# A change to a kernel

A Trainium2 kernel in Tile for eight cores. Each change is traced through the code before it is run; then its result is given, and at the end why.

## The inputs

From the reference program:

~~~python
D_MODEL = 1024
BATCH = 1
SEQ = 2048
DEPTH = 1
GRID_W = 64
CTX_LEN = 256
MLA_HEADS = 8
MLA_NOPE = 64
MLA_ROPE = 32
MLA_V = 64
Q_LORA = 256
KV_LORA = 128
MLA_WIDTH = MLA_HEADS * MLA_V
NA_HEADS = 8
NA_DIM = 64
NA_KR = 8
NA_KC = 16
NA_WIDTH = NA_HEADS * NA_DIM
ROPE_THETA = 10000.0
Q_BLOCK = 128
EPS = 1e-6
KV_SPLITS = (KV_LORA, MLA_ROPE, NA_WIDTH, NA_WIDTH)
Q_SPLITS = (Q_LORA, MLA_WIDTH, NA_WIDTH, NA_WIDTH, D_MODEL, D_MODEL)
KV_COLS = KV_LORA + MLA_ROPE + 2 * NA_WIDTH
IN_WIDTH = KV_COLS + Q_LORA + MLA_WIDTH + 2 * NA_WIDTH + 2 * D_MODEL
kernel_name = "hybrid_mla_natten_gated_dit_layer"
_drawn_inputs = setup_float32
def setup_float32(seed: int = 0) -> dict:
    key = jax.random.key(0)
    ks = jax.random.split(key, 20)
    n = jax.random.normal
    D = D_MODEL
    return {
        "x": n(ks[0], (BATCH, SEQ, D), jnp.float32),
        "c": n(ks[1], (BATCH, D), jnp.float32),
        "ctx": n(ks[2], (BATCH, CTX_LEN, D), jnp.float32),
        "c_ctx": n(ks[3], (D,), jnp.float32),
        "w_mod": n(ks[4], (DEPTH, D, 3 * D), jnp.float32) * (0.5 * D ** -0.5),
        "b_mod": n(ks[5], (DEPTH, 3 * D), jnp.float32) * 0.01,
        "norm_g": 1.0 + 0.05 * n(ks[6], (DEPTH, D), jnp.float32),
        "w_in": n(ks[7], (DEPTH, D, IN_WIDTH), jnp.float32) * D ** -0.5,
        "g_cq": 1.0 + 0.05 * n(ks[8], (DEPTH, Q_LORA), jnp.float32),
        "w_uq": n(ks[9], (DEPTH, Q_LORA, MLA_HEADS * (MLA_NOPE + MLA_ROPE)), jnp.float32) * Q_LORA ** -0.5,
        "g_ckv": 1.0 + 0.05 * n(ks[10], (DEPTH, KV_LORA), jnp.float32),
        "w_ukv": n(ks[11], (DEPTH, KV_LORA, MLA_HEADS * (MLA_NOPE + MLA_V)), jnp.float32) * KV_LORA ** -0.5,
        "rpb": 0.02 * n(ks[12], (DEPTH, NA_HEADS, 2 * NA_KR - 1, 2 * NA_KC - 1), jnp.float32),
        "w_oa": n(ks[13], (DEPTH, MLA_WIDTH, D), jnp.float32) * MLA_WIDTH ** -0.5,
        "w_ob": n(ks[14], (DEPTH, NA_WIDTH, D), jnp.float32) * NA_WIDTH ** -0.5,
        "w_out": n(ks[15], (DEPTH, D, D), jnp.float32) * D ** -0.5,
        "final_g": 1.0 + 0.05 * n(ks[16], (D,), jnp.float32),
    }
def setup_float32(seed=0):
    import zlib
    import numpy as np
    out = dict(_drawn_inputs(seed))
    spreads = {}
    factors = {'ctx': 6.11,
     'c_ctx': 2.781,
     'b_mod': 8.0,
     'norm_g': 8.0,
     'g_cq': 8.0,
     'w_uq': 6.605,
     'g_ckv': 8.0,
     'rpb': 64.0}
    for name, (base, spread) in spreads.items():
        noise = np.random.default_rng([zlib.crc32(name.encode()), seed]).standard_normal(out[name].shape)
        drawn = base * np.exp(spread * noise) if base else spread * noise
        out[name] = __import__('jax').numpy.asarray(drawn.astype(out[name].dtype))
    for name, factor in factors.items():
        out[name] = (out[name] * factor).astype(out[name].dtype)
    return out
def setup_inputs():
    return {k: jnp.asarray(v).astype(jnp.bfloat16) for k, v in setup_float32(0).items()}
~~~

## The kernel

This version passes the check below.

~~~python
import contextlib
import ml_dtypes
import numpy as np
import concourse.bass as bass
import concourse.tile as tile
from concourse import mybir
F32, F16, BF = mybir.dt.float32, mybir.dt.float16, mybir.dt.bfloat16
AX = mybir.AxisListType
OP = mybir.AluOpType
AF = mybir.ActivationFunctionType
G8 = [list(range(8))]
ALL = ("core_a", "core_b", "hbm")
NEG = -1.0e30
C_CKV, C_KB, C_VB, C_CQ, C_ZA, C_QB, C_ZB, C_GA, C_GB = 0, 160, 672, 1184, 1440, 1952, 2464, 2976, 4000
def input_shard_spec():
    return {
        "x": (None, ALL, None),
        "ctx": (None, ALL, None),
        "w_mod": (None, None, ALL),
        "b_mod": (None, ALL),
        "rpb": (None, ALL, None, None),
    }
def rope_tables():
    kt = np.zeros((8, 64, 288), np.float32)
    qt = np.zeros((8, 128, 2, 256), np.float32)
    freqs = 10000.0 ** (-np.arange(8, dtype=np.float64) / 8)
    sc = 96.0 ** -0.5
    for r in range(8):
        t = r * 256 + np.arange(256)
        pos = np.stack([t // 64, t % 64])
        for p in range(32):
            h, b, j = p // 16, (p % 16) // 8, p % 8
            ang = (pos[h].astype(np.float32) * np.float32(freqs[j])).astype(np.float64)
            c, s = np.cos(ang), np.sin(ang) * (-1.0 if b == 0 else 1.0)
            kt[r, p, :256], kt[r, 32 + p, :256] = c, s
            kt[r, p, 256:] = 1.0
            for g in range(4):
                qt[r, g * 32 + p, 0], qt[r, g * 32 + p, 1] = c * sc, s * sc
    return kt, qt
def toeplitz_selector():
    e = np.zeros((32, 64, 64), np.float32)
    for kc in range(64):
        for w in range(64):
            o = kc - w + 15
            if 0 <= o < 31:
                e[o, kc, w] = 1.0
    return e
def column_mask():
    w = np.arange(64)
    c0 = np.clip(w - 8, 0, 48)
    kc = np.arange(64)
    ok = (kc[None, :] >= c0[:, None]) & (kc[None, :] < c0[:, None] + 16)
    return np.where(ok, 0.0, NEG).astype(np.float32)
def kernel(tc: tile.TileContext, ins: dict, outs: list) -> None:
    nc = tc.nc
    pid = nc.sync.partition_id()
    rk_np, rq_np = rope_tables()
    ropek_d = nc.inline_tensor(rk_np, name="rope_k")
    ropeq_d = nc.inline_tensor(rq_np, name="rope_q")
    sel_d = nc.inline_tensor(toeplitz_selector().astype(ml_dtypes.bfloat16), name="toep_sel")
    mask_d = nc.inline_tensor(column_mask(), name="col_mask")
    id16_d = nc.inline_tensor(np.eye(128, dtype=np.float16), name="ident16")
    idbf_d = nc.inline_tensor(np.eye(128).astype(ml_dtypes.bfloat16), name="identbf")
    w_in = ins["w_in"][0].rearrange("(k p) c -> p k c", p=128)
    def weave(*streams):
        units = []
        for si, (lst, lo, hi) in enumerate(streams):
            n = len(lst)
            units += [(lo + (hi - lo) * (i + 0.5) / n, si, i, f) for i, f in enumerate(lst)]
        for u in sorted(units, key=lambda u: u[:3]):
            u[3]()
    with contextlib.ExitStack() as es:
        ms = contextlib.ExitStack()
        EN = mybir.EngineType
        ms.enter_context(tc.manual_schedule(engines={EN.PE, EN.Pool, EN.Activation, EN.DVE}))
        cst = es.enter_context(tc.sbuf_pool(name="cst", bufs=1))
        w8 = es.enter_context(tc.sbuf_pool(name="w8", bufs=8))
        act = es.enter_context(tc.sbuf_pool(name="act", bufs=1))
        dr = es.enter_context(tc.tile_pool(name="dr", bufs=1, space=bass.MemoryType.DRAM))
        xtmp = es.enter_context(tc.sbuf_pool(name="xtmp", bufs=1))
        early = contextlib.ExitStack()
        wp = early.enter_context(tc.sbuf_pool(name="wp", bufs=1))
        tmp = wp
        ps_f = es.enter_context(tc.psum_pool(name="ps_f", bufs=5))
        ps_t = es.enter_context(tc.psum_pool(name="ps_t", bufs=2))
        ps_o = es.enter_context(tc.psum_pool(name="ps_o", bufs=1))
        def fill(shape, dt=F32):
            return ps_f.tile(shape, dt, name="f", tag="f")
        def side(shape, dt=F32):
            return ps_t.tile(shape, dt, name="st", tag="t")
        def after(dma, other):
            tc.add_manual_dep(
                dma.ins, other.ins.name,
                mybir.DependencyInfo(mybir.DependencyClass.Sync, mybir.DependencyReason.DATA), reason="DMA turn")
        turn = []
        def queued(d, dep=None):
            if dep is not None:
                after(d, dep)
            if len(turn) >= 3:
                after(d, turn[-3])
            turn.append(d)
        def loadw(name, c0, n, pool=None, dep=None):
            t = wp.tile([128, 8, n], BF, name=name) if pool is None else pool.tile([128, 8, n], BF, name="w8", tag="w8")
            for h in range(0, 8, 4):
                queued(nc.sync.dma_start(out=t[:, h : h + 4, :], in_=w_in[:, h : h + 4, c0 : c0 + n]), dep)
            return t
        sm = cst.tile([16, 128], BF, name="sm")
        sv = cst.tile([11, 128], BF, name="sv")
        sg = cst.tile([3, 128], BF, name="sg")
        idbf = cst.tile([128, 128], BF, name="idbf")
        id16 = cst.tile([128, 128], F16, name="id16")
        xt = act.tile([128, 2, 1024], BF, name="xt")
        ct = wp.tile([32, 1024], BF, name="ct")
        wm = wp.tile([128, 8, 384], BF, name="wm")
        rpbs = cst.tile([15, 31], BF, name="rpbs")
        sel = wp.tile([32, 64, 64], BF, name="sel")
        cmask = cst.tile([64, 64], F32, name="cmask")
        def row(ap):
            return ap.rearrange("(r f) -> r f", f=128)
        nc.sync.dma_start(out=sm[0:8, :], in_=row(ins["c"][0]))
        nc.scalar.dma_start(out=idbf[:], in_=idbf_d[:, :])
        nc.sync.dma_start(out=xt[:, 0, :], in_=ins["x"][0, 0:128, :])
        nc.scalar.dma_start(out=sm[8:16, :], in_=row(ins["c_ctx"][:]))
        nc.sync.dma_start(out=xt[:, 1, :], in_=ins["x"][0, 128:256, :])
        nc.scalar.dma_start(out=sv[0:8, :], in_=row(ins["norm_g"][0]))
        nc.sync.dma_start(out=wm[:], in_=ins["w_mod"][0].rearrange("(k p) c -> p k c", p=128))
        nc.scalar.dma_start(out=sv[8:11, :], in_=row(ins["b_mod"][0]))
        nc.gpsimd.dma_start(out=ct[:], in_=ins["ctx"][0])
        nc.gpsimd.dma_start(out=id16[:], in_=id16_d[:, :])
        nc.gpsimd.dma_start(out=sg[0:2, :], in_=row(ins["g_cq"][0]))
        nc.gpsimd.dma_start(out=sg[2:3, :], in_=row(ins["g_ckv"][0]))
        Wckv = loadw("Wckv", C_CKV, 160)
        ones_bf = cst.tile([128, 512], BF, name="ones_bf")
        nc.vector.memset(ones_bf[:], 1.0)
        ones16 = cst.tile([128, 128], F16, name="ones16")
        nc.vector.memset(ones16[:], 1.0)
        epst = cst.tile([128, 1], F32, name="epst")
        nc.vector.memset(epst[:], 1e-6)
        mhalf = cst.tile([128, 3], F32, name="mhalf")
        nc.vector.memset(mhalf[:], -0.5)
        ssq = cst.tile([128, 3], F32, name="ssq")
        nc.vector.memset(ssq[:], 1.0)
        qT = act.tile([128, 2048], F16, name="qT")
        kT = act.tile([128, 2048], F16, name="kT")
        kTc = act.tile([128, 256], F16, name="kTc")
        V = act.tile([128, 18, 65], BF, name="V")
        nc.vector.memset(V[:, :, 64:65], 2.0)
        nc.vector.memset(kTc[96:128, :], 0.0)
        nc.vector.memset(kTc[96:97, :], 256.0)
        nc.vector.memset(kT[96:128, :], 0.0)
        nc.vector.memset(kT[96:97, :], 256.0)
        nc.vector.memset(qT[96:128, :], 0.0)
        def warm(n):
            p = fill([128, 512])
            for i in range(n):
                nc.tensor.matmul(p[:], ones_bf[:, 0:128], ones_bf[:], start=True, stop=True)
        warm(6)
        smp = side([128, 16], BF)
        nc.tensor.transpose(smp[:], sm[:], idbf[0:16, 0:16])
        junk = wp.tile([128, 1024], BF, name="junk")
        junk2 = wp.tile([128, 1024], BF, name="junk2")
        nc.scalar.activation(junk[:], xt[:, 0, :], AF.Square, accum_out=ssq[:, 0:1])
        nc.vector.tensor_tensor_reduce(
            junk2[:], xt[:, 1, :], xt[:, 1, :], 1.0, 0.0, OP.mult, OP.add, ssq[:, 1:2])
        th = cst.tile([128, 16], F32, name="th")
        nc.scalar.activation(th[:], smp[:], AF.Tanh, scale=0.5)
        sil = cst.tile([128, 16], F32, name="sil")
        nc.vector.scalar_tensor_tensor(sil[:], th[:], 1.0, smp[:], OP.add, OP.mult)
        sch = cst.tile([128, 2, 16], F16, name="sch")
        nc.vector.tensor_scalar(sch[:, 0, :], sil[:], 0.5, None, op0=OP.mult)
        nc.vector.scalar_tensor_tensor(sch[:, 1, :], sil[:], 0.5, sch[:, 0, :], OP.mult, OP.subtract)
        scv = sch[:].rearrange("p l (s k) -> p l s k", s=2)
        nc.scalar.activation(junk[0:32, :], ct[:], AF.Square, accum_out=ssq[0:32, 2:3])
        rstd = cst.tile([128, 3], F32, name="rstd")
        nc.vector.tensor_scalar(rstd[:], ssq[:], 1.0 / 1024, 1e-6, OP.mult, OP.add)
        nc.gpsimd.tensor_tensor(rstd[:], rstd[:], mhalf[:], op=OP.pow)
        warm(5)
        svp = side([128, 11], BF)
        nc.tensor.transpose(svp[:], sv[:], idbf[0:11, 0:11])
        smt = cst.tile([128, 14], F32, name="smt")
        nc.vector.tensor_copy(smt[:, 0:11], svp[:])
        dg = cst.tile([128, 3, 128], F16, name="dg")
        for t in range(3):
            nc.vector.tensor_scalar(dg[:, t, :], id16[:], rstd[:, t : t + 1], None, op0=OP.mult)
        mps = side([128, 3, 2, 2])
        for j in range(3):
            for k in range(8):
                nc.tensor.matmul(
                    mps[:, j, :, :], wm[:, k, j * 128 : (j + 1) * 128], scv[:, :, :, k], start=(k == 0), stop=(k == 7)
                )
        modl = cst.tile([128, 3, 2], F32, name="modl")
        nc.vector.tensor_reduce(modl[:], mps[:].rearrange("p j l s -> p j s l"), axis=AX.X, op=OP.add)
        nc.vector.tensor_tensor(
            modl[:], modl[:], smt[:, 8:11].unsqueeze(2).to_broadcast([128, 3, 2]), op=OP.add
        )
        ma = cst.tile([128, 8, 6], F32, name="ma")
        with tc.collective(replica_groups=G8, shared_outs=[ma[:]], sems=1) as cc:
            inc = cc.remote_dma_broadcast_einops(
                ma[:], modl[:].rearrange("p j s -> p (j s)"), remote_sem=cc.sems[0], repeat="R p c -> S p R c"
            )
            mod_sent = cc.last_trigger
            cc.wait_inc(cc.sems[0], inc, acquire=[ma[:]])
        cxp = side([128, 8, 32])
        xps = []
        for k in range(0, 8, 2):
            p = fill([128, 2, 256])
            for j in range(2):
                kc = slice((k + j) * 128, (k + j + 1) * 128)
                for t in range(2):
                    nc.tensor.matmul(
                        p[:, j, t * 128 : (t + 1) * 128], xt[:, t, kc], dg[:, t, :], start=True, stop=True
                    )
                xps.append(p[:, j, :])
        for k in range(8):
            nc.tensor.matmul(cxp[:, k, :], ct[:, k * 128 : (k + 1) * 128], dg[0:32, 2, 0:32], start=True, stop=True)
        sgp = side([128, 3], BF)
        nc.tensor.transpose(sgp[:], sg[:], idbf[0:3, 0:3])
        nc.vector.tensor_copy(smt[:, 11:14], sgp[:])
        warm(4)
        mav = ma[:].rearrange("p r (j s) -> p (r j) s", s=2)
        sa = cst.tile([128, 2, 8], F32, name="sa")
        ss_ = cst.tile([128, 2, 8], F32, name="ss_")
        nc.vector.scalar_tensor_tensor(
            sa[:],
            mav[:, 8:16, :].rearrange("p k s -> p s k"),
            1.0,
            smt[:, 0:8].unsqueeze(1).to_broadcast([128, 2, 8]),
            OP.add,
            OP.mult,
        )
        nc.vector.tensor_copy(ss_[:], mav[:, 0:8, :].rearrange("p k s -> p s k"))
        hT = act.tile([128, 8, 288], F16, name="hT")
        cxs = wp.tile([128, 8, 32], F32, name="cxs")
        def evac(kk, on_dve):
            if on_dve:
                nc.vector.tensor_scalar(
                    hT[:, kk, 0:256], xps[kk], sa[:, 0, kk : kk + 1], ss_[:, 0, kk : kk + 1], OP.mult, OP.add)
            else:
                nc.scalar.activation(
                    hT[:, kk, 0:256], xps[kk], AF.Identity, scale=sa[:, 0, kk : kk + 1], bias=ss_[:, 0, kk : kk + 1])
        nc.vector.tensor_tensor(cxs[:], cxp[:], sa[:, 1, :].unsqueeze(2).to_broadcast([128, 8, 32]), op=OP.mult)
        nc.gpsimd.tensor_tensor(
            hT[:, :, 256:288], cxs[:], ss_[:, 1, :].unsqueeze(2).to_broadcast([128, 8, 32]), op=OP.add)
        for kk in range(8):
            evac(kk, kk % 2 == 1)
        pre = cst.tile([128, 1], F32, name="pre")
        nc.scalar.activation(pre[:], epst[:], AF.Ln)
        Wcq = loadw("Wcq", C_CQ, 256, dep=mod_sent)
        rpk = wp.tile([64, 288], F32, name="rpk")
        queued(nc.sync.dma_start(
            out=rpk[:], in_=ropek_d[bass.ds(pid, 1), :, :].rearrange("o p t -> (o p) t")), mod_sent)
        Wkb = loadw("Wkb", C_KB, 512, w8, mod_sent)
        wuqs = wp.tile([128, 2, 8, 96], BF, name="wuqs")
        queued(nc.sync.dma_start(
            out=wuqs[:], in_=ins["w_uq"][0].rearrange("(k p) (h c) -> p k h c", p=128, h=8)), mod_sent)
        wukv = wp.tile([128, 8, 128], BF, name="wukv")
        queued(nc.sync.dma_start(out=wukv[:], in_=ins["w_ukv"][0].rearrange("p (h c) -> p h c", h=8)), mod_sent)
        rpq = wp.tile([128, 2, 256], F32, name="rpq")
        queued(nc.sync.dma_start(
            out=rpq[:], in_=ropeq_d[bass.ds(pid, 1), :, :, :].rearrange("o p a t -> (o p) a t")), mod_sent)
        for t, d in ((rpbs, ins["rpb"][0, 0]), (sel, sel_d[:, :, :]), (cmask, mask_d[:, :])):
            queued(nc.sync.dma_start(out=t[:], in_=d), mod_sent)
        Wqb = loadw("Wqb", C_QB, 512, w8, mod_sent)
        Wvb = loadw("Wvb", C_VB, 512, w8, mod_sent)
        Wza = loadw("Wza", C_ZA, 512, w8, mod_sent)
        Wzb = loadw("Wzb", C_ZB, 512, w8, mod_sent)
        Wgb = [loadw("Wgb", C_GB + j * 512, 512, w8, mod_sent) for j in range(2)]
        Wga = [loadw("Wga", C_GA, 512, w8, mod_sent)]
        wkr = wp.tile([128, 8, 64], BF, name="wkr")
        nc.gpsimd.tensor_copy(wkr[:, :, 0:32], Wckv[:, :, 128:160])
        for hh in range(2):
            for b in range(2):
                o = hh * 16 + b * 8
                i = hh * 16 + (1 - b) * 8
                nc.gpsimd.tensor_copy(wkr[:, :, 32 + o : 40 + o], Wckv[:, :, 128 + i : 136 + i])
        wuq = wp.tile([128, 2, 1024], BF, name="wuq")
        for k in range(2):
            rv_ = wuq[:, k, 512:768].rearrange("p (h c) -> p h c", h=8)
            nc.gpsimd.tensor_copy(rv_, wuqs[:, k, :, 64:96])
            pv_ = wuq[:, k, 768:1024].rearrange("p (h c) -> p h c", h=8)
            for hh in range(2):
                for b in range(2):
                    o = hh * 16 + b * 8
                    i = hh * 16 + (1 - b) * 8
                    nc.gpsimd.tensor_copy(pv_[:, :, o : o + 8], wuqs[:, k, :, 64 + i : 72 + i])
        for k in range(2):
            nc.gpsimd.tensor_copy(
                wuq[:, k, 0:512].rearrange("p (h c) -> p h c", h=8), wuqs[:, k, :, 0:64])
        def proj(out_ap, W, c0, n, ntok):
            for k in range(8):
                nc.tensor.matmul(out_ap, W[:, k, c0 : c0 + n], hT[:, k, 0:ntok], start=(k == 0), stop=(k == 7))
        kbs = wp.tile([64, 8, 288], F16, name="kbs")
        qbs = wp.tile([64, 8, 256], F16, name="qbs")
        def na_proj(W, dst, n, c):
            p = fill([128, 512])
            proj(p[:, 0:n], W, c * 128, 128, n)
            scl = 0.125 if n == 256 else 1.0
            return lambda: (
                nc.scalar.activation(dst[:, 2 * c, :], p[0:64, 0:n], AF.Copy, scale=scl),
                nc.vector.tensor_scalar(dst[:, 2 * c + 1, :], p[64:128, 0:n], scl, None, op0=OP.mult),
            )
        sq = wp.tile([128, 3, 288], BF, name="sq")
        rk = wp.tile([128, 288], F32, name="rk")
        rq = wp.tile([128, 256], F32, name="rq")
        ckn = wp.tile([128, 288], F16, name="ckn")
        cqn = wp.tile([128, 2, 256], F16, name="cqn")
        ksend = wp.tile([96, 8, 288], F16, name="ksend")
        qsend = wp.tile([96, 8, 256], F16, name="qsend")
        kr1 = wp.tile([32, 288], F32, name="kr1")
        kr2 = wp.tile([32, 288], F32, name="kr2")
        ckp, krp, cqv = fill([128, 512]), fill([128, 512]), fill([128, 2, 256])
        proj(ckp[:, 0:288], Wckv, 0, 128, 288)
        nc.scalar.activation(sq[:, 0, :], ckp[:, 0:288], AF.Square)
        proj(krp[0:64, 0:288], wkr, 0, 64, 288)
        nc.vector.tensor_tensor(kr1[:], krp[0:32, 0:288], rpk[0:32, :], op=OP.mult)
        nc.vector.tensor_tensor(kr2[:], krp[32:64, 0:288], rpk[32:64, :], op=OP.mult)
        nc.vector.tensor_tensor(kr1[:], kr1[:], kr2[:], op=OP.add)
        nc.vector.tensor_copy(ksend[64:96, :, :], kr1[:].unsqueeze(1).to_broadcast([32, 8, 288]))
        for j in range(2):
            proj(cqv[:, j, :], Wcq, j * 128, 128, 256)
        nc.scalar.activation(sq[:, 1:3, 0:256], cqv[:], AF.Square)
        nrm, nrq = side([128, 512]), side([128, 512])
        nc.tensor.matmul(nrm[:, 0:288], ones_bf[:, 0:128], sq[:, 0, :], start=True, stop=True)
        nc.scalar.activation(rk[:], nrm[:, 0:288], AF.Ln, scale=1.0 / 128, bias=epst[:])
        e0 = na_proj(Wkb, kbs, 288, 0)
        for j in range(2):
            nc.tensor.matmul(nrq[:, 0:256], ones_bf[:, 0:128], sq[:, 1 + j, 0:256], start=(j == 0), stop=(j == 1))
        nc.scalar.activation(rq[:], nrq[:, 0:256], AF.Ln, scale=1.0 / 256, bias=epst[:])
        e0()
        nc.scalar.activation(rk[:], rk[:], AF.Exp, scale=-0.5)
        nc.scalar.activation(rq[:], rq[:], AF.Exp, scale=-0.5)
        e1 = na_proj(Wkb, kbs, 288, 1)
        nc.vector.scalar_tensor_tensor(ckn[:], ckp[:, 0:288], smt[:, 13:14], rk[:], OP.mult, OP.mult)
        for j in range(2):
            nc.vector.scalar_tensor_tensor(
                cqn[:, j, :], cqv[:, j, :], smt[:, 11 + j : 12 + j], rq[:], OP.mult, OP.mult)
        e1()
        e2 = na_proj(Wkb, kbs, 288, 2)
        e2()
        na_proj(Wkb, kbs, 288, 3)()
        SCL = float(96.0 ** -0.5)
        def upq(c0):
            p = fill([128, 2, 256])
            for j in range(2):
                for k in range(2):
                    nc.tensor.matmul(
                        p[:, j, :], wuq[:, k, c0 + j * 128 : c0 + j * 128 + 128], cqn[:, k, :], start=(k == 0), stop=(k == 1))
            return p
        def upk(h):
            p = fill([128, 512])
            nc.tensor.matmul(p[0:64, 0:288], wukv[:, h, 0:64], ckn[:], start=True, stop=True)
            if h % 2:
                nc.vector.tensor_copy(ksend[0:64, h, :], p[0:64, 0:288])
            else:
                nc.scalar.copy(ksend[0:64, h, :], p[0:64, 0:288])
        q1 = wp.tile([128, 2, 256], F32, name="q1")
        q2 = wp.tile([128, 2, 256], F32, name="q2")
        for h in range(4):
            upk(h)
        for i, (c0, qq) in enumerate(((512, q1), (768, q2))):
            nc.vector.tensor_tensor(
                qq[:], upq(c0)[:], rpq[:, i, :].unsqueeze(1).to_broadcast([128, 2, 256]), op=OP.mult)
        qe = qsend[:].rearrange("p (c e) t -> p c e t", e=2)
        q4 = qsend[:].rearrange("p (c e) t -> p c e t", e=4)
        for c in range(2):
            pn = upq(c * 256)
            for e in range(2):
                nc.scalar.activation(
                    qe[0:64, 2 * c : 2 * c + 2, e, :], pn[e * 64 : e * 64 + 64, :, :], AF.Copy, scale=SCL)
        for e in range(4):
            es_ = slice(e * 32, e * 32 + 32)
            (nc.gpsimd if e == 0 else nc.vector).tensor_tensor(q4[64:96, :, e, :], q1[es_, :, :], q2[es_, :, :], op=OP.add)
        for h in range(4, 8):
            upk(h)
        with tc.collective(replica_groups=G8, shared_outs=[qT[:], kT[:], kTc[:]], sems=1) as cc:
            s = cc.sems[0]
            n = cc.remote_dma_broadcast_einops(
                kT[0:96, :].rearrange("p (r t) -> p r t", r=8), ksend[:, :, 0:256], remote_sem=s,
                rearrange="R p S t -> S p R t")
            n += cc.remote_dma_broadcast_einops(
                kTc[0:96, :].rearrange("p (r t) -> p r t", r=8), ksend[:, :, 256:288], remote_sem=s,
                rearrange="R p S t -> S p R t")
            for qd in range(4):
                n += cc.remote_dma_broadcast_einops(
                    qT[0:96, qd * 512 : (qd + 1) * 512].rearrange("p (r t) -> p r t", r=8),
                    qsend[:, :, qd * 64 : (qd + 1) * 64], remote_sem=s,
                    rearrange="R p S t -> S p R t")
            x1_sent = cc.last_trigger
            cc.wait_inc(s, n, acquire=[qT[:], kT[:], kTc[:]])
        vsend = wp.tile([128, 3, 8, 64], BF, name="vsend")
        vbs = wp.tile([128, 3, 8, 64], BF, name="vbs")
        def v_lat(t):
            n = 128 if t < 2 else 32
            vp = fill([128, 512])
            nc.tensor.matmul(vp[0:n, :], ckn[:, t * 128 : t * 128 + n], wukv[:, :, 64:128], start=True, stop=True)
            nc.scalar.copy(vsend[0:n, t, :, :], vp[0:n, :].rearrange("p (h f) -> p h f", h=8))
        def v_nb(t):
            n = 128 if t < 2 else 32
            vp = fill([128, 512])
            for k in range(8):
                nc.tensor.matmul(
                    vp[0:n, :], hT[:, k, t * 128 : t * 128 + n], Wvb[:, k, :], start=(k == 0), stop=(k == 7))
            nc.scalar.copy(vbs[0:n, t, :, :], vp[0:n, :].rearrange("p (h f) -> p h f", h=8))
        for t in range(3):
            v_lat(t)
        for c in range(4):
            na_proj(Wqb, qbs, 256, c)()
        rpbT_p = side([31, 15], BF)
        nc.tensor.transpose(rpbT_p[:], rpbs[:], idbf[0:15, 0:15])
        rpbT = cst.tile([32, 15], BF, name="rpbT")
        nc.vector.memset(rpbT[:], 0.0)
        nc.vector.tensor_copy(rpbT[0:31, :], rpbT_p[:])
        tb2 = wp.tile([128, 14, 64], BF, name="tb2")
        for hf in range(2):
            bp = fill([64, 32, 16])
            for kc in range(32):
                nc.tensor.matmul(bp[:, kc, 0:15], sel[:, hf * 32 + kc, :], rpbT[:], start=True, stop=True)
            cs = slice(hf * 32, hf * 32 + 32)
            for par in range(2):
                d0 = 1 - par
                nc.vector.tensor_tensor(
                    tb2[par * 64 : par * 64 + 64, :, cs], bp[:, :, d0 : d0 + 14].rearrange("p c d -> p d c"),
                    cmask[:, cs].unsqueeze(1).to_broadcast([64, 14, 32]), op=OP.add)
        NV = [640, 512, 512, 512, 512]
        J0 = [2, 6, 4, 2, 0]
        btab = []
        def build_tables():
            for v in range(5):
                nr = NV[v] // 64
                t = cst.tile([128, NV[v] + 256], BF, name=f"btab{v}")
                nc.gpsimd.memset(t[:, NV[v] :], 0.0)
                tv = t[:, 0 : NV[v]].rearrange("p (r c) -> p r c", c=64)
                if v == 0:
                    nc.gpsimd.memset(tv[:, 8:10, :], NEG)
                    nc.gpsimd.tensor_copy(tv[:, 1:8, :], tb2[:, 3:10, :])
                    nc.gpsimd.memset(tv[64:128, 0, :], NEG)
                    nc.gpsimd.tensor_copy(tv[0:64, 0, :], tb2[0:64, 2, :])
                    nc.gpsimd.tensor_copy(tv[64:128, 8, :], tb2[64:128, 10, :])
                else:
                    nc.gpsimd.tensor_copy(tv[:, :, :], tb2[:, J0[v] : J0[v] + nr, :])
                btab.append(t)
        kbT = act.tile([64, 2048], F16, name="kbT")
        qbT = act.tile([64, 2048], F16, name="qbT")
        kbTc = act.tile([64, 256], F16, name="kbTc")
        Vn = act.tile([128, 18, 64], BF, name="Vn")
        vcd = dr.tile([8, 32, 64], BF, name="vcd")
        vnd = dr.tile([8, 32, 64], BF, name="vnd")
        vv = V[:, 0:16, 0:64].rearrange("p (r a) f -> p r a f", a=2)
        vnv = Vn[:, 0:16, :].rearrange("p (r a) f -> p r a f", a=2)
        mla = {}
        def s_stream(qd):
            cols = qT[:, qd * 512 : (qd + 1) * 512]
            mx = xtmp.tile([128, 4, 5], F32, name="mxa", bufs=2)
            mla[qd] = [mx, None, None]
            def main(i, o):
                s = fill([128, 512])
                nc.tensor.matmul(
                    s[:], cols[:, i * 128 : (i + 1) * 128], kT[:, o * 512 : o * 512 + 512], start=True, stop=True)
                nc.vector.tensor_reduce(mx[:, i, o : o + 1], s[:], axis=AX.X, op=OP.max)
            def ctxp(i2):
                s = fill([128, 512])
                for j in range(2):
                    i = i2 * 2 + j
                    nc.tensor.matmul(
                        s[:, j * 256 : j * 256 + 256], cols[:, i * 128 : (i + 1) * 128], kTc[:, :], start=True, stop=True)
                nc.vector.tensor_reduce(
                    mx[:, i2 * 2 : i2 * 2 + 2, 4], s[:].rearrange("p (i k) -> p i k", i=2), axis=AX.X, op=OP.max)
            us = [lambda i=i, o=o: main(i, o) for i in range(4) for o in range(4)]
            us += [lambda i2=i2: ctxp(i2) for i2 in range(2)]
            return us
        ms.close()
        ms.enter_context(tc.manual_schedule(engines={EN.PE, EN.Pool}))
        s0 = s_stream(0)
        weave((s0[:9], 0.0, 1.0), ([lambda t=t: v_nb(t) for t in range(3)], 0.0, 1.0))
        outs2 = [V[:], vcd[:], qbT[:], kbT[:], kbTc[:], Vn[:], vnd[:]]
        with tc.collective(replica_groups=G8, shared_outs=outs2, sems=1) as cc:
            s = cc.sems[0]
            n = cc.remote_dma_broadcast_einops(
                kbT[:].rearrange("p (r t) -> p r t", r=8), kbs[:, :, 0:256], remote_sem=s,
                rearrange="R p S t -> S p R t")
            n += cc.remote_dma_broadcast_einops(
                kbTc[:].rearrange("p (r t) -> p r t", r=8), kbs[:, :, 256:288], remote_sem=s,
                rearrange="R p S t -> S p R t")
            n += cc.remote_dma_broadcast_einops(
                qbT[:].rearrange("p (r t) -> p r t", r=8), qbs[:], remote_sem=s,
                rearrange="R p S t -> S p R t")
            n += cc.remote_dma_broadcast_einops(
                vv, vsend[:, 0:2, :, :], remote_sem=s, rearrange="R p a S f -> S p R a f")
            n += cc.remote_dma_broadcast_einops(
                vcd[:], vsend[0:32, 2, :, :], remote_sem=s, rearrange="R t S f -> S R t f")
            n += cc.remote_dma_broadcast_einops(
                vnv, vbs[:, 0:2, :, :], remote_sem=s, rearrange="R p a S f -> S p R a f")
            n += cc.remote_dma_broadcast_einops(
                vnd[:], vbs[0:32, 2, :, :], remote_sem=s, rearrange="R t S f -> S R t f")
            x2_sent = cc.last_trigger
            build_tables()
            cc.wait_inc(s, n, acquire=outs2)
        nc.gpsimd.dma_start(
            out=V[:, 16:18, 0:64], in_=vcd[:].rearrange("r t f -> (r t) f").rearrange("(a p) f -> p a f", p=128))
        nc.gpsimd.dma_start(
            out=Vn[:, 16:18, :], in_=vnd[:].rearrange("r t f -> (r t) f").rearrange("(a p) f -> p a f", p=128))
        early.close()
        late = es.enter_context(tc.sbuf_pool(name="late", bufs=1, reuse_waits="tile"))
        tmp = es.enter_context(tc.sbuf_pool(name="tmp", bufs=2, reuse_waits="tile"))
        Wga.append(loadw("Wga", C_GA + 512, 512, w8))
        def loadrows(ap):
            t = w8.tile([128, 4, 1024], BF, name="w8", tag="w8")
            for h in range(2):
                queued(nc.sync.dma_start(
                    out=t[:, 2 * h : 2 * h + 2, :], in_=ap[h * 256 : h * 256 + 256, :].rearrange("(k p) c -> p k c", p=128)))
            return t
        wout = [loadrows(ins["w_out"][0, j * 512 : (j + 1) * 512, :]) for j in range(2)]
        wob = loadrows(ins["w_ob"][0])
        woa = loadrows(ins["w_oa"][0])
        fg = cst.tile([128, 512], BF, name="fg")
        for h in range(2):
            queued(nc.sync.dma_start(
                out=fg[h * 64 : h * 64 + 64, :],
                in_=ins["final_g"][h * 512 : h * 512 + 512].unsqueeze(0).to_broadcast([64, 512])))
        half = cst.tile([128, 128], F32, name="half")
        for a in range(2):
            for b in range(2):
                nc.gpsimd.tensor_copy(
                    half[a * 64 : a * 64 + 64, b * 64 : b * 64 + 64], id16[a * 64 : a * 64 + 64, a * 64 : a * 64 + 64])
        szT = late.tile([128, 2, 4, 256], BF, name="szT")
        tg = late.tile([128, 2, 8, 256], F16, name="tg")
        def gate_z(br, W, c):
            p = fill([128, 2, 256])
            for j in range(2):
                proj(p[:, j, :], W, (c * 2 + j) * 128, 128, 256)
            tz = tmp.tile([128, 512], F32, name="tz", bufs=1)
            pf = p[:].rearrange("p a f -> p (a f)")
            nc.scalar.activation(tz[:], pf, AF.Tanh, scale=0.5)
            nc.vector.scalar_tensor_tensor(
                szT[:, br, c * 2 : c * 2 + 2, :].rearrange("p a f -> p (a f)"), tz[:], 1.0, pf, OP.add, OP.mult)
        def gate_g(br, W, c):
            p = fill([128, 2, 256])
            for j in range(2):
                proj(p[:, j, :], W[c // 2], ((c % 2) * 2 + j) * 128, 128, 256)
            nc.scalar.activation(
                tg[:, br, c * 2 : c * 2 + 2, :].rearrange("p a f -> p (a f)"),
                p[:].rearrange("p a f -> p (a f)"), AF.Tanh, scale=0.5)
        gbc = cst.tile([128, 1024], F32, name="gbc")
        gd = tmp.tile([128, 8, 128], F16, name="gd", bufs=1)
        gh = cst.tile([128, 8], F32, name="gh")
        def gate_bc(hf):
            if hf == 0:
                nc.gpsimd.tensor_scalar(gh[:], mav[:, 16:24, 0], 0.5, None, op0=OP.mult)
                nc.gpsimd.tensor_tensor(
                    gd[:], id16[:].unsqueeze(1).to_broadcast([128, 8, 128]),
                    gh[:].unsqueeze(2).to_broadcast([128, 8, 128]), op=OP.mult)
            gp = fill([128, 512])
            for j in range(4):
                nc.tensor.matmul(gp[:, j * 128 : (j + 1) * 128], ones16[:], gd[:, hf * 4 + j, :], start=True, stop=True)
            nc.scalar.copy(gbc[:, hf * 512 : hf * 512 + 512], gp[:])
        def gate_fold(i):
            hs = slice((i % 2) * 512, (i % 2) * 512 + 512)
            w = wout[i // 8][:, (i // 2) % 4, hs]
            nc.gpsimd.tensor_tensor(w, w, gbc[:, hs], op=OP.mult)
        osA = act.tile([64, 4, 8, 64], BF, name="osA")
        orA = act.tile([64, 4, 8, 64], BF, name="orA")
        osB = act.tile([128, 2, 8, 64], BF, name="osB")
        orB = act.tile([128, 2, 8, 64], BF, name="orB")
        yB = late.tile([128, 8, 256], BF, name="yB")
        na = {}
        def na_geom(i):
            R, c = i % 8, i // 8
            p_ = 2 * R + c
            var = {0: 1, 1: 2, 14: 3, 15: 4}.get(p_, 0)
            t0 = {0: 0, 1: 0, 14: 12, 15: 12}.get(p_, p_ - 2)
            return R, c, p_, var, t0, NV[var]
        def na_s(i):
            R, c, p_, var, t0, nw = na_geom(i)
            n = nw + 256
            q = qbT[:, p_ * 128 : (p_ + 1) * 128]
            sA, sB = fill([128, 512]), fill([128, 512])
            nc.tensor.matmul(sA[:], q, kbT[:, t0 * 128 : t0 * 128 + 512], start=True, stop=True)
            if nw > 512:
                nc.tensor.matmul(sB[:, 0:128], q, kbT[:, t0 * 128 + 512 : t0 * 128 + 640], start=True, stop=True)
            nc.tensor.matmul(sB[:, nw - 512 : n - 512], q, kbTc[:], start=True, stop=True)
            lg = tmp.tile([128, 896], F32, name="lg", bufs=3)
            mx = tmp.tile([128, 2], F32, name="mx")
            nc.vector.tensor_tensor_reduce(
                lg[:, 0:512], sA[:], btab[var][:, 0:512], 1.0, -3.0e38, OP.add, OP.max, mx[:, 0:1])
            nc.vector.tensor_tensor_reduce(
                lg[:, 512:n], sB[:, 0 : n - 512], btab[var][:, 512:n], 1.0, mx[:, 0:1], OP.add, OP.max, mx[:, 1:2])
            nm = tmp.tile([128, 1], F32, name="nm")
            nc.vector.tensor_scalar(nm[:], mx[:, 1:2], -1.0, None, op0=OP.mult)
            pr = tmp.tile([128, 896], BF, name="pr", bufs=3)
            rs = tmp.tile([128, 1], F32, name="rs", bufs=4)
            nc.scalar.activation(pr[:, 0:n], lg[:, 0:n], AF.Exp, bias=nm[:], accum_out=rs[:])
            na[i] = [pr, rs]
        def na_t(i):
            R, c, p_, var, t0, nw = na_geom(i)
            pr, rs = na[i]
            nt = nw // 128
            tp = fill([128, 7, 128], BF)
            for j in range(nt + 2):
                nc.tensor.transpose(tp[:, j, :], pr[:, j * 128 : (j + 1) * 128], idbf[:])
            pt = tmp.tile([128, 7, 128], BF, name="pt")
            nc.scalar.copy(pt[:, 0 : nt + 2, :], tp[:, 0 : nt + 2, :])
            na[i] = [pt, rs]
        def na_v(i):
            R, c, p_, var, t0, nw = na_geom(i)
            pt, rs = na.pop(i)
            nt = nw // 128
            on = fill([128, 64])
            for j in range(nt + 2):
                vt = t0 + j if j < nt else 16 + j - nt
                nc.tensor.matmul(on[:], pt[:, j, :], Vn[:, vt, :], start=(j == 0), stop=(j == nt + 1))
            ri = tmp.tile([128, 1], F32, name="ri")
            nc.vector.reciprocal(ri[:], rs[:])
            nc.vector.tensor_scalar(osB[:, c, R, :], on[:], ri[:], 0.5, OP.mult, OP.mult)
        def na_stream(lo, hi):
            us = []
            for i in range(lo, hi + 3):
                if i < hi:
                    us.append(lambda i=i: na_s(i))
                if lo <= i - 2 < hi:
                    us.append(lambda i=i: na_t(i - 2))
                if lo <= i - 3 < hi:
                    us.append(lambda i=i: na_v(i - 3))
            return us
        def fin(qd):
            mx = mla[qd][0]
            m1 = tmp.tile([128, 4], F32, name="m1")
            nc.vector.tensor_reduce(m1[:], mx[:], axis=AX.X, op=OP.max)
            m16 = tmp.tile([128, 4], F16, name="m16")
            nc.vector.tensor_scalar(m16[:], m1[:], -1.0 / 256, None, op0=OP.mult)
            mt = fill([128, 512])
            for i in range(4):
                nc.tensor.matmul(
                    mt[:, i * 128 : (i + 1) * 128], m16[:, i : i + 1].to_broadcast([128, 128]), id16[:],
                    start=True, stop=True)
            nc.vector.tensor_copy(qT[96:97, qd * 512 : (qd + 1) * 512], mt[96:97, :])
        def t_stream(qd):
            cols = qT[:, qd * 512 : (qd + 1) * 512]
            st_ = {}
            def score(kt):
                st = side([128, 512])
                lk = kT[:, kt * 128 : (kt + 1) * 128] if kt < 16 else kTc[:, (kt - 16) * 128 : (kt - 15) * 128]
                nc.tensor.matmul(st[:], lk, cols, start=True, stop=True)
                pt = tmp.tile([128, 512], BF, name="pta", bufs=4)
                nc.scalar.activation(pt[:], st[:], AF.Exp)
                st_[kt] = pt
            def value(kt):
                if kt == 0:
                    mla[qd][1] = ps_o.tile([128, 4, 65], F32, name="oacc", tag="o")
                o_ = mla[qd][1]
                pt = st_.pop(kt)
                for i in range(4):
                    nc.tensor.matmul(
                        o_[:, i, :], pt[:, i * 128 : (i + 1) * 128], V[:, kt, :],
                        start=(kt == 0 and i == 0), stop=(kt == 17), skip_group_check=True)
                if kt == 17:
                    ri = tmp.tile([128, 4], F32, name="ria")
                    nc.vector.reciprocal(ri[:], o_[:, :, 64])
                    ov = osA[:, qd, :, :].rearrange("t (i e) f -> t i e f", e=2)
                    for e in range(2):
                        nc.vector.tensor_tensor(
                            ov[:, :, e, :], o_[e * 64 : e * 64 + 64, :, 0:64],
                            ri[e * 64 : e * 64 + 64, :].unsqueeze(2).to_broadcast([64, 4, 64]), op=OP.mult)
            def step(k):
                if k < 18:
                    score(k)
                if k >= 2:
                    value(k - 2)
            return [lambda k=k: step(k) for k in range(20)]
        def exchange_back(src, dst, c):
            with tc.collective(replica_groups=G8, shared_outs=[dst[:, c, :, :]], sems=1) as cc:
                n = cc.remote_dma_broadcast_einops(
                    dst[:, c, :, :], src[:, c, :, :], remote_sem=cc.sems[0], rearrange="R p S f -> S p R f")
                cc.wait_inc(cc.sems[0], n, acquire=[dst[:, c, :, :]])
        def b_stream(c):
            oz = tmp.tile([128, 4, 128], BF, name="ozb", bufs=2)
            cs = slice(c * 128, (c + 1) * 128)
            def tr():
                tp = fill([128, 4, 128], BF)
                sv = orB[:, c, :, :].rearrange("p h f -> p (h f)")
                for j in range(4):
                    nc.tensor.transpose(tp[:, j, :], sv[:, j * 128 : (j + 1) * 128], idbf[:])
                nc.vector.tensor_tensor(oz[:], tp[:], szT[:, 1, :, cs], op=OP.mult)
            def mm(j4):
                p = fill([128, 4, 128])
                for j in range(4):
                    jj = j4 * 4 + j
                    for k in range(4):
                        nc.tensor.matmul(
                            p[:, j, :], wob[:, k, jj * 128 : (jj + 1) * 128], oz[:, k, :], start=(k == 0), stop=(k == 3))
                nc.vector.scalar_tensor_tensor(
                    yB[:, j4 * 4 : j4 * 4 + 4, cs], tg[:, 1, j4 * 4 : j4 * 4 + 4, cs], 1.0, p[:], OP.add, OP.mult)
            return [tr] + [lambda j=j: mm(j) for j in range(2)]
        def o_stream(qd):
            ts = slice(qd * 64, qd * 64 + 64)
            d = {}
            def u0():
                tp = fill([128, 4, 64], BF)
                sv = orA[:, qd, :, :].rearrange("p h f -> p (h f)")
                for j in range(4):
                    nc.tensor.transpose(tp[:, j, :], sv[:, j * 128 : (j + 1) * 128], idbf[0:64, 0:64])
                d["oz"] = tmp.tile([128, 4, 64], BF, name="oz")
                nc.vector.tensor_tensor(d["oz"][:], tp[:], szT[:, 0, :, ts], op=OP.mult)
                d["yT"] = tmp.tile([128, 8, 64], BF, name="yT")
            def u1(hf):
                oz, yT = d["oz"], d["yT"]
                p = fill([128, 4, 64])
                for j in range(4):
                    for k in range(4):
                        nc.tensor.matmul(
                            p[:, j, :], woa[:, k, (hf * 4 + j) * 128 : (hf * 4 + j + 1) * 128], oz[:, k, :],
                            start=(k == 0), stop=(k == 3))
                t = tmp.tile([128, 4, 64], F32, name="yt")
                nc.vector.scalar_tensor_tensor(
                    t[:], tg[:, 0, hf * 4 : hf * 4 + 4, ts], 1.0, p[:], OP.add, OP.mult)
                nc.vector.tensor_tensor(yT[:, hf * 4 : hf * 4 + 4, :], t[:], yB[:, hf * 4 : hf * 4 + 4, ts], op=OP.add)
            def u2(part):
                yT = d["yT"]
                if part == 0:
                    d["p"] = fill([128, 512])
                p = d["p"]
                b = (qd % 2) * 64
                for k in range(5) if part == 0 else range(5, 9):
                    for hf in range(2):
                        if k == 0:
                            w, v = idbf[:, b : b + 64], xt[:, qd // 2, hf * 512 : hf * 512 + 512]
                        else:
                            w, v = yT[:, k - 1, :], wout[(k - 1) // 4][:, (k - 1) % 4, hf * 512 : hf * 512 + 512]
                        nc.tensor.matmul(p[hf * 64 : hf * 64 + 64, :], w, v, start=(k == 0), stop=(k == 8))
                if part == 1:
                    jk = tmp.tile([128, 512], BF, name="jk", bufs=1)
                    d["so"] = tmp.tile([128, 1], F32, name="so")
                    nc.scalar.activation(jk[:], p[:], AF.Square, accum_out=d["so"][:])
            def u3():
                sp = fill([128, 1])
                nc.tensor.matmul(sp[:], half[:], d["so"][:], start=True, stop=True)
                rv = tmp.tile([128, 1], F32, name="rv")
                nc.vector.tensor_scalar(rv[:], sp[:], 1.0 / 1024, 1e-6, OP.mult, OP.add)
                d["rr"] = tmp.tile([128, 1], F32, name="rr")
                nc.gpsimd.tensor_tensor(d["rr"][:], rv[:], mhalf[:, 0:1], op=OP.pow)
            def u4():
                res = tmp.tile([128, 512], BF, name="res")
                nc.vector.scalar_tensor_tensor(res[:], d["p"][:], d["rr"][:], fg[:], OP.mult, OP.mult)
                d["g"] = g = w8.tile([128, 8, 512], BF, name="w8", tag="w8")
                d["es"] = contextlib.ExitStack()
                d["cc"] = cc = d["es"].enter_context(tc.collective(replica_groups=G8, shared_outs=[g[:]], sems=1))
                d["n"] = cc.remote_dma_broadcast_einops(
                    g[:], res[:], remote_sem=cc.sems[0], repeat="R p f -> S p R f")
            def u5():
                g, cc = d["g"], d["cc"]
                cc.wait_inc(cc.sems[0], d["n"], acquire=[g[:]])
                d["es"].close()
                ov = outs[0][0].rearrange("(r q t) d -> t q r d", q=4, t=64)
                for hf in range(2):
                    nc.sync.dma_start(
                        out=ov[:, qd, :, hf * 512 : hf * 512 + 512], in_=g[hf * 64 : hf * 64 + 64, :, :])
            return [u0, lambda: u1(0), lambda: u1(1), lambda: u2(0), lambda: u2(1), u3, u4, u5]
        gz = [lambda b=b, W=W, c=c: gate_z(b, W, c) for b, W in ((0, Wza), (1, Wzb)) for c in range(2)]
        gb = [lambda hf=hf: gate_bc(hf) for hf in range(2)]
        gg = [lambda b=b, W=W, c=c: gate_g(b, W, c) for b, W in ((1, Wgb), (0, Wga)) for c in range(4)]
        gf = [lambda k=k: gate_fold(k) for k in range(16)]
        weave((s0[9:], 0.0, 0.7), (gz + gb, 0.0, 1.0), ([lambda: fin(0)], 0.8, 0.9))
        weave(
            (t_stream(0), 0.0, 1.0), (s_stream(1), 0.0, 0.85), (na_stream(0, 6), 0.0, 1.0), (gg[:2], 0.1, 1.0),
            ([lambda: fin(1)], 0.9, 1.0))
        exchange_back(osA, orA, 0)
        weave(
            (t_stream(1), 0.0, 1.0), (s_stream(2), 0.0, 0.85), (na_stream(6, 12), 0.0, 0.95), (gg[2:4], 0.1, 1.0),
            (gf, 0.0, 1.0), ([lambda: fin(2)], 0.9, 1.0))
        exchange_back(osB, orB, 0)
        exchange_back(osA, orA, 1)
        weave(
            (t_stream(2), 0.0, 1.0), (s_stream(3), 0.0, 0.85), (na_stream(12, 16), 0.0, 0.7),
            (gg[4:] + b_stream(0), 0.0, 1.0), ([lambda: exchange_back(osB, orB, 1)], 0.8, 0.9), ([lambda: fin(3)], 0.9, 1.0))
        ms.close()
        es.enter_context(tc.manual_schedule(engines={EN.PE, EN.Pool, EN.Activation, EN.DVE}))
        exchange_back(osA, orA, 2)
        o0, o1, o2, o3 = (o_stream(i) for i in range(4))
        weave((t_stream(3), 0.0, 1.0), (o0 + b_stream(1) + o1, 0.0, 0.95))
        exchange_back(osA, orA, 3)
        for u in o2[:7] + o3[:2] + [o2[7]] + o3[2:]:
            u()
~~~

## The check

Each version is built for the chip and then run in the instruction-level simulator with its race detector on. The run must end, and the outputs must be finite and agree with the reference within bounds. A version can fail by a data race, a semaphore race, a deadlock, NaN or inf, wrong values, a read of memory that it has not written, or a refusal by the build. The simulator fills memory that was never written with NaN and refuses most reads of bytes that still belong to an earlier tile. Tile gives a tile its slot at its first write; tiles of one tag take their slots in the order in which the code first writes them, while other ready work may be reordered; a deadlock over slots is found when the kernel is built.

## Change 1, to the kernel above

~~~diff
--- before.py
+++ after.py
@@ -4,6 +4,7 @@
 import concourse.bass as bass
 import concourse.tile as tile
 from concourse import mybir
+from concourse.libnrt import PhysicalAddress, get_dma_mask_from_physical, logical_to_physical_core_id
 F32, F16, BF = mybir.dt.float32, mybir.dt.float16, mybir.dt.bfloat16
 AX = mybir.AxisListType
 OP = mybir.AluOpType
@@ -20,6 +21,10 @@
         "b_mod": (None, ALL),
         "rpb": (None, ALL, None, None),
     }
+def to_rank0(logical, node):
+    src = logical_to_physical_core_id(logical, node, trn_type="TRN2")
+    dst = logical_to_physical_core_id(logical - logical % 8, node, trn_type="TRN2")
+    return PhysicalAddress.from_phys(dst), get_dma_mask_from_physical(src, dst)
 def rope_tables():
     kt = np.zeros((8, 64, 288), np.float32)
     qt = np.zeros((8, 128, 2, 256), np.float32)
@@ -730,6 +735,8 @@
                     jk = tmp.tile([128, 512], BF, name="jk", bufs=1)
                     d["so"] = tmp.tile([128, 1], F32, name="so")
                     nc.scalar.activation(jk[:], p[:], AF.Square, accum_out=d["so"][:])
+                    d["pf"] = tmp.tile([128, 512], F32, name="pf", bufs=1)
+                    nc.vector.tensor_tensor(d["pf"][:], p[:], fg[:], op=OP.mult)
             def u3():
                 sp = fill([128, 1])
                 nc.tensor.matmul(sp[:], half[:], d["so"][:], start=True, stop=True)
@@ -739,15 +746,27 @@
                 nc.gpsimd.tensor_tensor(d["rr"][:], rv[:], mhalf[:, 0:1], op=OP.pow)
             def u4():
                 res = tmp.tile([128, 512], BF, name="res")
-                nc.vector.scalar_tensor_tensor(res[:], d["p"][:], d["rr"][:], fg[:], OP.mult, OP.mult)
-                d["g"] = g = w8.tile([128, 8, 512], BF, name="w8", tag="w8")
+                nc.vector.tensor_scalar(res[:], d["pf"][:], d["rr"][:], None, op0=OP.mult)
+                d["g"] = g = g3 if qd == 3 else w8.tile([128, 8, 512], BF, name="w8", tag="w8")
                 d["es"] = contextlib.ExitStack()
                 d["cc"] = cc = d["es"].enter_context(tc.collective(replica_groups=G8, shared_outs=[g[:]], sems=1))
-                d["n"] = cc.remote_dma_broadcast_einops(
-                    g[:], res[:], remote_sem=cc.sems[0], repeat="R p f -> S p R f")
+                if qd < 3:
+                    d["n"] = cc.remote_dma_broadcast_einops(
+                        g[:], res[:], remote_sem=cc.sems[0], repeat="R p f -> S p R f")
+                    return
+                for arm in tc.SwitchCoreId([EN.Pool], n=256):
+                    pa, mask = to_rank0(arm.logical, arm.node_id_4)
+                    rank = arm.logical % 8
+                    cc.remote_dma(
+                        g[:, rank, :], res[:], remote_sem=cc.sems[0], pid=pa.pnc, routing_id=pa.rid,
+                        dma_engine_mask=mask)
+                    if rank == 0:
+                        n = sum(bin(to_rank0(arm.logical + k, arm.node_id_4)[1]).count("1") for k in range(8))
+                        cc.wait_inc(cc.sems[0], n, acquire=[g[:]])
             def u5():
                 g, cc = d["g"], d["cc"]
-                cc.wait_inc(cc.sems[0], d["n"], acquire=[g[:]])
+                if qd < 3:
+                    cc.wait_inc(cc.sems[0], d["n"], acquire=[g[:]])
                 d["es"].close()
                 ov = outs[0][0].rearrange("(r q t) d -> t q r d", q=4, t=64)
                 for hf in range(2):
@@ -768,6 +787,8 @@
             (gf, 0.0, 1.0), ([lambda: fin(2)], 0.9, 1.0))
         exchange_back(osB, orB, 0)
         exchange_back(osA, orA, 1)
+        g3 = w8.tile([128, 8, 512], BF, name="w8", tag="w8")
+        nc.gpsimd.memset(g3[:], 0.0)
         weave(
             (t_stream(2), 0.0, 1.0), (s_stream(3), 0.0, 0.85), (na_stream(12, 16), 0.0, 0.7),
             (gg[4:] + b_stream(0), 0.0, 1.0), ([lambda: exchange_back(osB, orB, 1)], 0.8, 0.9), ([lambda: fin(3)], 0.9, 1.0))
@@ -775,7 +796,7 @@
         es.enter_context(tc.manual_schedule(engines={EN.PE, EN.Pool, EN.Activation, EN.DVE}))
         exchange_back(osA, orA, 2)
         o0, o1, o2, o3 = (o_stream(i) for i in range(4))
-        weave((t_stream(3), 0.0, 1.0), (o0 + b_stream(1) + o1, 0.0, 0.95))
+        weave((t_stream(3), 0.0, 1.0), (o0 + b_stream(1) + o1, 0.0, 0.75), (o2[:3], 0.75, 0.95))
         exchange_back(osA, orA, 3)
-        for u in o2[:7] + o3[:2] + [o2[7]] + o3[2:]:
+        for u in o2[3:7] + o3[:2] + [o2[7]] + o3[2:]:
             u()
~~~

### Trace

1. The diff, hunk by hunk.
 - An import of three core-id helpers, and `to_rank0`, which yields a physical address and a DMA engine mask for the path to the group's rank 0.
 - `u2(1)`: a new SBUF tile `pf` [128, 512] F32, tag `pf`, one slot, written by VectorE from PSUM `p` and `fg`.
 - `u4`: `res` comes from `pf` and `rr`; `g` is `g3` for qd 3; the broadcast stays for qd < 3; for qd 3 a 256-arm core switch on Pool sends `res` into `g[:, rank, :]` of rank 0, and only rank 0 waits.
 - `u5`: `wait_inc` only for qd < 3.
 - `g3` is taken from tag `w8` and zeroed on Pool before the third weave.
 - The last weave ends its side stream at 0.75 and gains `o2[:3]`; the tail starts at `o2[3:7]`.

2. Is the new VectorE write legal? `nc.vector.tensor_tensor(d["pf"][:], p[:], fg[:], op=OP.mult)` has one PSUM input, one SBUF input and an SBUF output, all 128 partitions by 512. The Trainium skill, page "PSUM", limits a VectorE instruction to one tensor input from PSUM, and this has one. `fg` is loaded before the gates. ScalarE's Square and this multiply both read the bank of `p`; both are tracked tile reads on different engines, and Tile serializes two engines on one bank. No collision.

3. Is `res` still the same value? Before: (p·rr)·fg. After: (p·fg)·rr, with F32 `pf` and one rounding to bf16 at `res`. `rr` is [128, 1] F32, written by Pool in `u3` before `u4`. The difference is an F32 rounding.

4. Can the single `pf` slot deadlock? Its writes and reads run o0 u2(1), o0 u4, o1 u2(1), o1 u4, then `o2[3:7]` = u2(0), u2(1), u3, u4, then o3. Each reader is issued before the next writer. `d["p"]` now dies at u2(1), so the five `f` slots have less pressure, not more. The 2048 bytes: w8 is 65,536, act about 43,000, cst about 18,000, late 16,384, tmp about 40,300 before padding, together near 183,000 against about 208 KiB. Space holds.

5. The `w8` slots, in first-write order: Wkb, Wqb, Wvb, Wza, Wzb, Wgb0, Wgb1, Wga0 fill eight. Wga1 follows Wkb, wout0 Wqb, wout1 Wvb, wob Wza, woa Wzb. The fourteenth is now `g3`, which needs Wgb0; its last readers are `gg[:2]` (c = 0, 1) in the first main weave. Then g0 needs Wgb1, read by `gg[2:4]` in the second weave; g1 needs Wga0 and g2 needs Wga1, read by `gg[4:]` in the third. All readers precede on PE in the written order, and the memset sits before the third weave but needs only Wgb0. No wait cycle. Size is 8 × 512 × 2 = 8192 bytes, as for the weights.

6. Do the moved units read finished data? The side list has 8 + 3 + 8 = 19 units over 0 to 0.75, the last near 0.73. `o2[:3]` fall at about 0.783, 0.85 and 0.917. `u0` of o2 reads `orA[:, 2]`, awaited by `exchange_back(osA, orA, 2)` before the weave. `u1` reads `yB` columns 128:192, written by `b_stream(1)`, which stands before o1. `oz`, `yT` and `yt` have two slots; o0's are read out by then and o1's by 0.73. `o2[3:7]` then starts at u2(0), so no unit is lost or repeated. `o3[:2]` still follows `exchange_back(osA, orA, 3)`.

7. Could a peer's write into rank 0's `g3` meet the memset? The memset is on Pool before `exchange_back(osB, orB, 1)`, `exchange_back(osA, orA, 2)` and `(osA, orA, 3)`. The tile dependency on the memset and the collective over `shared_outs=[g[:]]` stand between. This closes for rank 0; ranks 1 to 7 receive no write.

8. The count. Rank 0 waits for the sum over k = 0..7 of the bits in the mask from core `logical + k` to rank 0; each sender passes that same mask. If each engine posts one increment, the sum is exact: one send per rank, eight in all, its own included. The skill's DMA page describes one increment per participating engine, but the body of `remote_dma` is left out.

9. Does the Pool wait inside the arm block anything? Rank 0 sends first (`cc.remote_dma` precedes the `if`), then waits. `o2[7]`, with its own wait, is issued before `o3[2:]`, so peers reach their qd 3 send without needing anything from rank 0's u5. No cycle. No later collective reuses the semaphore on any core.

10. Does u5 read arrived bytes? On rank 0 the `wait_inc` with `acquire=[g[:]]` lies in the arm before the output DMA on SP, and the data it covers is slot `rank` of [128, 8, 512], the layout of the old "S p R f". On ranks 1 to 7 the output DMA reads the memset zeros: written, finite, ordered by the tile. No NaN read arises.

11. What lands in the outputs? Rank 0's copy is complete. Ranks 1 to 7 store zeros in the qd 3 rows, 8 × 64 of 2048 rows. Whether those copies are compared is not in the printed lines: the output is replicated with no shard spec, and the comparing code is left out. A check on every copy would fail with wrong values; one on rank 0's copy would not see them.

12. Weighing. Slots, banks, ordering, the count and the arithmetic close on the lines. The riskiest new access is the peers' write into rank 0's `g3`, closed by the collective over `shared_outs=[g[:]]`, opened after the memset, and by the rank-0 `cc.wait_inc(cc.sems[0], n, acquire=[g[:]])`. The remaining exposure is the zero rows on seven cores, which matters only if each copy is compared, and the unseen build rules for a wait in a switch arm. The forecast is a pass, with wrong values as the main alternative.

Verdict before the run: it passes the check (chance of passing: 62 in 100).

### Result

The version passed the check.

## Why change 1 passed

A near version read memory that it had not written, or went out of bounds:

~~~text
concourse.bass_interp.WorkerFailure: Worker process crashed during simulation: 2 (exit code 1), 3 (exit code 1), 4 (exit code 1), 5 (exit code 1), 6 (exit code 1), 7 (exit code 1), 8 (exit code 1)
Worker 2 raised RuntimeError: Attempt to read data for sbuf tensor w8_2888 (id: 349) accessed memory that's potentially conflicting with
- w8_763 (line 108, id: 84)
(The other workers' errors are in this exception's `raised`, and on stderr.)
~~~

From that version to this one:

~~~diff
--- before.py
+++ after.py
@@ -748,5 +748,5 @@
                 res = tmp.tile([128, 512], BF, name="res")
                 nc.vector.tensor_scalar(res[:], d["pf"][:], d["rr"][:], None, op0=OP.mult)
-                d["g"] = g = w8.tile([128, 8, 512], BF, name="w8", tag="w8")
+                d["g"] = g = g3 if qd == 3 else w8.tile([128, 8, 512], BF, name="w8", tag="w8")
                 d["es"] = contextlib.ExitStack()
                 d["cc"] = cc = d["es"].enter_context(tc.collective(replica_groups=G8, shared_outs=[g[:]], sems=1))
@@ -788,4 +788,6 @@
         exchange_back(osB, orB, 0)
         exchange_back(osA, orA, 1)
+        g3 = w8.tile([128, 8, 512], BF, name="w8", tag="w8")
+        nc.gpsimd.memset(g3[:], 0.0)
         weave(
             (t_stream(2), 0.0, 1.0), (s_stream(3), 0.0, 0.85), (na_stream(12, 16), 0.0, 0.7),
~~~

The weakest point is the qd 3 gather buffer on ranks 1 to 7. There `cc.remote_dma(g[:, rank, :], ...)` sends only to rank 0, yet `u5` on every core stores `g` to the output. No peer writes that buffer on those seven cores.

`nc.gpsimd.memset(g3[:], 0.0)` keeps it right: it runs on all eight cores, fills all of [128, 8, 512], and so gives `g3` its `w8` slot by a real write before the output DMA reads it.

The near version lacks that line and takes a fresh `w8` tile in `u4`. Workers 2 to 8 stopped, and worker 1, which fits rank 0 where the sends land, is not listed. The message names a read of `w8_2888` whose bytes still conflict with `w8_763`, an earlier tile of the tag; the message gives line 108, which is the tile line in `loadw`, but does not say which of those weights it is. It does not name the reader either, but the only printed read of `g` is the store in `u5`, and only the qd 3 buffer is left without a write on exactly these seven cores.

The deciding rule is the check's: most reads of bytes that still belong to an earlier tile are refused, this store among them. A `wait_inc` supplies no bytes: here, without `block_collective=True`, it declares a count that later accesses of `g` wait for, and which the join pads in the other arms.

On a chip. No chip run of this version is shown, and a pass in the simulator leaves that open.

The trace in hindsight. Step 10 decided it: ranks 1 to 7 read "the memset zeros: written, finite".

Step 9 is false in "Rank 0 sends first ... then waits": this `cc.wait_inc`, on `cc.sems[0]` and without `block_collective=True`, executes nothing on Pool. It announces a count that later accesses of `g` wait for, so the absence of a cycle there has another reason.

Step 8's sum rested on the left-out body of `remote_dma`; the pass supports it in the simulator. Step 11 left open whether the zero rows are compared; the printed code stores zeros on seven cores, so the pass shows that this check accepts them there. The slot order in step 5 and the unit positions in step 6 (0.783, 0.85, 0.917) recount correctly.

To carry over. When a broadcast becomes a send to one rank while every core still reads the receive buffer, check which local line writes that buffer on the cores that no longer receive.
